# A change to a kernel

A Trainium2 kernel in Tile for eight cores. Each change is traced through the code before it is run; then its result is given, and at the end why.

## The inputs

From the reference program:

~~~python
D_MODEL = 1024
BATCH = 1
SEQ = 1024
DEPTH = 1
BRANCH_WIDTH = D_MODEL // 2
N_BRANCHES = 3
GM_CHUNK = 128
GM_GROUPS = 8
GM_GROUP_DIM = BRANCH_WIDTH // GM_GROUPS
DN_HEADS = 4
DN_HEAD_DIM = BRANCH_WIDTH // DN_HEADS
DN_CHUNK = 64
CONV_WIDTH = 4
SB_HEADS = 8
SB_HEAD_DIM = BRANCH_WIDTH // SB_HEADS
SB_BLOCK = 128
D_FF = 4 * D_MODEL
NORM_EPS = 1e-6
PROJ_SIZES = (BRANCH_WIDTH, BRANCH_WIDTH, BRANCH_WIDTH, BRANCH_WIDTH, BRANCH_WIDTH, BRANCH_WIDTH, DN_HEADS, DN_HEADS, BRANCH_WIDTH, BRANCH_WIDTH, BRANCH_WIDTH, N_BRANCHES * D_MODEL)
P_IN = 9 * BRANCH_WIDTH + 2 * DN_HEADS + N_BRANCHES * D_MODEL
kernel_name = "hybrid_gated_gmlp_deltanet_stickbreaking"
_drawn_inputs = setup_float32
def setup_float32(seed: int = 0) -> dict:
    key = jax.random.key(0)
    ks = jax.random.split(key, 16)
    f32 = jnp.float32
    nrm = lambda k, shp: jax.random.normal(k, shp, f32)
    x = nrm(ks[0], (BATCH, SEQ, D_MODEL))
    norm_g = 1.0 + 0.05 * nrm(ks[1], (DEPTH, 4, D_MODEL))
    w_in = nrm(ks[2], (DEPTH, D_MODEL, P_IN)) * D_MODEL ** -0.5
    b_in = 0.01 * nrm(ks[3], (DEPTH, P_IN))
    sgu_ln_g = 1.0 + 0.05 * nrm(ks[4], (DEPTH, BRANCH_WIDTH))
    sgu_ln_b = 0.01 * nrm(ks[5], (DEPTH, BRANCH_WIDTH))
    w_spatial = nrm(ks[6], (DEPTH, GM_GROUPS, GM_CHUNK, GM_CHUNK)) * GM_CHUNK ** -0.5
    b_spatial = 1.0 + 0.05 * nrm(ks[7], (DEPTH, GM_GROUPS, GM_CHUNK))
    conv_w = nrm(ks[8], (DEPTH, CONV_WIDTH, 3 * BRANCH_WIDTH)) * CONV_WIDTH ** -0.5
    a_log = jnp.log(jax.random.uniform(ks[9], (DEPTH, DN_HEADS), f32, 1.0, 16.0))
    dt = jnp.exp(jax.random.uniform(ks[10], (DEPTH, DN_HEADS), f32, float(np.log(1e-3)), float(np.log(1e-1))))
    dt_bias = dt + jnp.log(-jnp.expm1(-dt))
    dn_norm_g = 1.0 + 0.05 * nrm(ks[11], (DEPTH, DN_HEAD_DIM))
    w_branch = nrm(ks[12], (DEPTH, N_BRANCHES, BRANCH_WIDTH, D_MODEL)) * BRANCH_WIDTH ** -0.5
    w_out = nrm(ks[13], (DEPTH, D_MODEL, D_MODEL)) * D_MODEL ** -0.5
    w_ff1 = nrm(ks[14], (DEPTH, D_MODEL, D_FF)) * D_MODEL ** -0.5
    w_ff2 = nrm(ks[15], (DEPTH, D_FF, D_MODEL)) * D_FF ** -0.5
    return {"x": x, "norm_g": norm_g, "w_in": w_in, "b_in": b_in,
            "sgu_ln_g": sgu_ln_g, "sgu_ln_b": sgu_ln_b, "w_spatial": w_spatial, "b_spatial": b_spatial,
            "conv_w": conv_w, "a_log": a_log, "dt_bias": dt_bias, "dn_norm_g": dn_norm_g,
            "w_branch": w_branch, "w_out": w_out, "w_ff1": w_ff1, "w_ff2": w_ff2}
def setup_float32(seed=0):
    import zlib
    import numpy as np
    out = dict(_drawn_inputs(seed))
    spreads = {}
    factors = {'b_in': 4.605, 'sgu_ln_g': 4.056, 'sgu_ln_b': 8.0, 'b_spatial': 2.834, 'dn_norm_g': 2.815}
    for name, (base, spread) in spreads.items():
        noise = np.random.default_rng([zlib.crc32(name.encode()), seed]).standard_normal(out[name].shape)
        drawn = base * np.exp(spread * noise) if base else spread * noise
        out[name] = jnp.asarray(drawn.astype(out[name].dtype))
    for name, factor in factors.items():
        out[name] = (out[name] * factor).astype(out[name].dtype)
    return out
def setup_inputs():
    return {k: jnp.asarray(v).astype(jnp.bfloat16) for k, v in setup_float32(0).items()}
~~~

## The kernel

This version passes the check below.

~~~python
import numpy as np
import ml_dtypes
import concourse.bass as bass
import concourse.tile as tile
from concourse import mybir
BF = mybir.dt.bfloat16
F32 = mybir.dt.float32
AF = mybir.ActivationFunctionType
OP = mybir.AluOpType
AX = mybir.AxisListType
CORES = ("core_a", "core_b", "hbm")
GROUPS = [list(range(8))]
EPS = 1e-6
def input_shard_spec():
    return {
        "x": (None, CORES, None),
        "w_spatial": (None, CORES, None, None),
        "b_spatial": (None, CORES, None),
        "sgu_ln_g": (None, CORES),
        "sgu_ln_b": (None, CORES),
    }
def _consts():
    i = np.arange(128)
    ident = np.eye(128)
    up_incl = (i[:, None] <= i[None, :]) * 1.0
    up_strict = (i[:, None] < i[None, :]) * 1.0
    lo_strict = (i[:, None] > i[None, :]) * 1.0
    lo_incl = (i[:, None] >= i[None, :]) * 1.0
    ones = np.ones((128, 128))
    mats = [ident, up_incl, up_strict, lo_strict, lo_incl, ones]
    for b in range(7):
        jj, ii = i[:, None], i[None, :]
        m = ((jj >> (b + 1)) == (ii >> (b + 1))) & (((ii >> b) & 1) == 1) & (((jj >> b) & 1) == 0)
        mats.append(m * 1.0)
    cb = np.concatenate(mats, axis=1).astype(np.float32)
    eh = np.zeros((128, 128), np.float32)
    for r in range(8):
        for p in range(128):
            if r // 2 == p // 32:
                eh[r, p] = 1.0 / 128
    cf = np.concatenate([up_incl, ones, eh], axis=1).astype(np.float32)
    return cb, cf
def kernel(tc, ins, outs):
    nc = tc.nc
    x, norm_g, w_in, b_in = ins["x"], ins["norm_g"], ins["w_in"], ins["b_in"]
    out = outs[0]
    cb_np, cf_np = _consts()
    cb_d = nc.inline_tensor(cb_np.astype(ml_dtypes.bfloat16), name="cstb")
    cf_d = nc.inline_tensor(cf_np, name="cstf")
    pid = nc.sync.partition_id()
    head = pid // 2
    half = pid % 2
    pidv = nc.vector.partition_id()
    headv = pidv // 2
    import contextlib
    with contextlib.ExitStack() as es:
        cp = es.enter_context(tc.sbuf_pool(name="cp", bufs=1))
        wp = es.enter_context(tc.sbuf_pool(name="wring", bufs=5))
        tp = es.enter_context(tc.sbuf_pool(name="tmp", bufs=2))
        ps = es.enter_context(tc.psum_pool(name="ps", bufs=1))
        def T(shape, dt=BF, name=None, **k):
            return cp.tile(shape, dt, name=name, **k)
        def bank(i, dt=F32):
            return ps.tile([128, 512 if dt == F32 else 1024], dt, name=f"B{i}", tag=f"B{i}")
        phases = {}
        marks = []
        def late(i):
            tc.add_manual_dep(i.ins, marks[0].ins.name, mybir.DependencyInfo(mybir.DependencyClass.NoSync, mybir.DependencyReason.DATA), reason="not before its operands are loaded")
        def A(ph, o, i, f, **k):
            r = nc.scalar.activation(o, i, f, **k)
            phases.setdefault(ph, []).append(r)
            return r
        def qt(shape, dt, name, tag="qa", bufs=4):
            return tp.tile(shape, dt, name=name, tag=tag, bufs=bufs)
        wv = w_in[0].rearrange("(kt p) c -> p kt c", p=128)
        bi = b_in[0]
        ld = nc.sync.dma_start
        ls = nc.scalar.dma_start
        cb = T([128, cb_np.shape[1]], name="cb")
        cf = T([128, cf_np.shape[1]], F32, name="cf")
        g0c = T([128, 8], name="g0c")
        g2c = T([128, 8], name="g2c")
        xo = T([128, 1024], name="xo")
        wtm = T([128, 8, 136], name="wtm", tag="wtm")
        wg = [T([128, 8, 128], name=f"wg{g}", tag=f"wg{g}") for g in range(4)]
        wz = T([128, 8, 64], name="wz")
        wg.append(wz)
        def sec(dst, off, w, idx, mul):
            ld(out=dst, in_=wv[:, :, bass.ds(idx * mul + off, w)])
        nc.scalar.dma_start(out=cb[:, 0:128], in_=cb_d[:, 0:128])
        nc.scalar.dma_start(out=g0c[:], in_=norm_g[0, 0].rearrange("(kt p) -> p kt", p=128))
        ld(out=xo[:], in_=x[0])
        bcol = T([128, 5], name="bcol")
        pidp = nc.scalar.partition_id()
        headp = pidp // 2
        sec(wtm[:, :, 0:64], 512, 64, pid, 64)
        sec(wtm[:, :, 64:128], 4104, 64, pid, 64)
        ld(out=wtm[:, :, 128:136], in_=wv[:, :, 3072:3080])
        sec(wg[0][:], 1024, 128, head, 128)
        sec(wg[1][:], 1536, 128, head, 128)
        sec(wg[2][:, :, 0:64], 3080, 64, pid, 64)
        sec(wg[2][:, :, 64:128], 2048, 64, pid, 64)
        sec(wg[3][:, :, 0:64], 3592, 64, pid, 64)
        sec(wg[3][:, :, 64:128], 0, 64, pid, 64)
        sec(wz[:], 2560, 64, pid, 64)
        brow = T([1, 136], name="brow")
        ls(out=brow[:, 0:64], in_=bi[bass.ds(pidp * 64 + 512, 64)].unsqueeze(0))
        ls(out=brow[:, 64:128], in_=bi[bass.ds(pidp * 64 + 4104, 64)].unsqueeze(0))
        ls(out=brow[:, 128:136], in_=bi[3072:3080].unsqueeze(0))
        def cbm(k):
            return cb[:, k * 128:(k + 1) * 128]
        ident, up_incl, up_strict, lo_strict, lo_incl, ones = [cbm(k) for k in range(6)]
        lev = [cbm(6 + b) for b in range(7)]
        Uf, onesf, eh = cf[:, 0:128], cf[:, 128:256], cf[:, 256:384]
        ones1 = cb[0:1, 5 * 128:6 * 128]
        junk = T([128, 1024], name="junk")
        mhalf = T([128, 1], F32, name="mhalf")
        nc.vector.memset(mhalf[:], -0.5)
        def powm(o, i, cols):
            nc.gpsimd.tensor_tensor(o, i, mhalf[:].to_broadcast([128, cols]) if cols > 1 else mhalf[:], OP.pow)
        def rstd(o, i, scale):
            nc.vector.tensor_scalar(o, i, scale, EPS, OP.mult, OP.add)
            powm(o, o, 1)
        ssx = T([128, 1], F32, name="ssx")
        nc.scalar.activation(junk[:], xo[:], AF.Square, accum_out=ssx[:])
        rstd(ssx[:], ssx[:], 1.0 / 1024)
        xn = T([128, 1024], name="xn", tag="nwT")
        nc.vector.tensor_scalar(xn[:], xo[:], ssx[:], None, OP.mult)
        hTo = [T([128, 512], name=f"hTo{i}") for i in range(2)]
        hTT = [T([128, 8, 512], name=f"hT{i}", tag=f"hT{i}") for i in range(2)]
        allst = T([128, 8, 48], F32, name="allst")
        yr = [T([128, 512], name=f"yr{b}") for b in range(3)]
        ssr = T([8, 128], F32, name="ssr")
        cc_cm = tc.collective(replica_groups=GROUPS, shared_outs=[hTT[0][:], hTT[1][:], allst[:], yr[0][:], yr[1][:], yr[2][:], ssr[:]], sems=6)
        cc = cc_cm.__enter__()
        inc_h = [None] * 2
        for i in range(2):
            p = bank(i, BF)
            for k in range(4):
                kk = i * 4 + k
                nc.tensor.transpose(p[:, k * 128:(k + 1) * 128], xn[:, kk * 128:(kk + 1) * 128], ident)
            nc.vector.tensor_mul(hTo[i][:].rearrange("p (a b) -> p a b", a=4), p[:, 0:512].rearrange("p (a b) -> p a b", a=4),
                                 g0c[:, i * 4:i * 4 + 4].unsqueeze(2).to_broadcast([128, 4, 128]))
            inc_h[i] = cc.remote_dma_broadcast_einops(hTT[i][:], hTo[i][:], remote_sem=cc.sems[4 + i], repeat="R p f -> S p R f")
        dtb = T([128, 1], name="dtb")
        alg = T([128, 1], name="alg")
        ls(out=cf[:], in_=cf_d[:, :])
        ls(out=cb[:, 128:], in_=cb_d[:, 128:])
        ls(out=dtb[:], in_=ins["dt_bias"][0, bass.ds(headp, 1)].partition_broadcast(128))
        ls(out=alg[:], in_=ins["a_log"][0, bass.ds(headp, 1)].partition_broadcast(128))
        for (off, idx, mul, w, p0, c) in [(1024, headp, 128, 128, 0, 0), (1536, headp, 128, 128, 0, 1),
                                          (3080, pidp, 64, 64, 0, 2), (2048, pidp, 64, 64, 64, 2),
                                          (3592, pidp, 64, 64, 0, 3), (0, pidp, 64, 64, 64, 3),
                                          (2560, pidp, 64, 64, 0, 4)]:
            ls(out=bcol[p0:p0 + w, c:c + 1], in_=bi[bass.ds(idx * mul + off, w)].unsqueeze(1))
        cwq = T([128, 4], name="cwq")
        cwk = T([128, 4], name="cwk")
        cwv = T([128, 4], name="cwv")
        cw = ins["conv_w"][0].rearrange("j c -> c j")
        ls(out=cwq[:], in_=cw[bass.ds(headp * 128, 128), :])
        ls(out=cwk[:], in_=cw[bass.ds(headp * 128 + 512, 128), :])
        ls(out=cwv[64:128, :], in_=cw[bass.ds(pidp * 64 + 1024, 64), :])
        dng = T([64, 1], name="dng")
        ld(out=dng[:], in_=ins["dn_norm_g"][0, bass.ds(half * 64, 64)].unsqueeze(1))
        wsp = T([128, 128], name="wsp")
        ld(out=wsp[:], in_=ins["w_spatial"][0, 0])
        bsp = T([1, 128], name="bsp")
        ld(out=bsp[:], in_=ins["b_spatial"][0, 0].unsqueeze(0))
        lng = T([128, 1], name="lng")
        ld(out=lng[64:128, :], in_=ins["sgu_ln_g"][0].unsqueeze(1))
        lnb = T([128, 64], name="lnb")
        ld(out=lnb[:], in_=ins["sgu_ln_b"][0].partition_broadcast(128))
        ld(out=g2c[:], in_=norm_g[0, 2].rearrange("(kt p) -> p kt", p=128))
        bgate = T([6, 512], name="bgate")
        ld(out=bgate[:], in_=bi[4616:7688].rearrange("(a b) -> a b", a=6))
        for i in range(2):
            cc.wait_inc(cc.sems[4 + i], inc_h[i], acquire=[hTT[i][:]])
        wgate = []
        for c in range(6):
            w = wp.tile([128, 8, 512], BF, name="wr", tag="wr")
            if c == 0:
                nc.vector.tensor_copy(w[0:1, 0, 0:1], hTT[0][0:1, 0, 0:1])
            ld(out=w[:], in_=wv[:, :, 4616 + c * 512:4616 + (c + 1) * 512])
            wgate.append(w)
        dq = T([128, 4, 128], name="dq")
        dk = T([128, 4, 128], name="dk")
        dv = T([128, 4, 64], name="dv")
        for (d, c, p0, w) in ((dq, cwq, 0, 128), (dk, cwk, 0, 128), (dv, cwv, 64, 64)):
            for j in range(4):
                nc.gpsimd.tensor_scalar(d[p0:p0 + w, j, :], ident[p0:p0 + w, p0:p0 + w], c[p0:p0 + w, j:j + 1], 1.0, OP.mult, OP.mult)
        av = T([128, 8, 64], F32, name="av")
        cv = T([128, 8, 64], name="cv")
        bd = T([128, 8, 8], F32, name="bd")
        stat = T([128, 8, 6], F32, name="stat")
        for n in range(8):
            p = bank([2, 3, 6, 7][n % 4])
            for k in range(8):
                nc.tensor.matmul(p[:, 0:136], lhsT=hTT[k // 4][:, n, (k % 4) * 128:(k % 4) * 128 + 128], rhs=wtm[:, k, :], start=(k == 0), stop=False)
            nc.tensor.matmul(p[:, 0:136], lhsT=ones1, rhs=brow[:], start=False, stop=True)
            A(0, av[:, n, :], p[:, 0:64], AF.Gelu)
            mk = nc.vector.tensor_copy(bd[:, n, :], p[:, 128:136])
            nc.vector.tensor_copy(cv[:, n, :], p[:, 64:128])
            marks.append(mk)
        beta = T([128, 8], F32, name="beta")
        dec = T([128, 8], F32, name="dec")
        nc.vector.tensor_copy(dec[:].unsqueeze(2), bd[:, :, bass.ds(headv + 4, 1)])
        nc.vector.tensor_copy(beta[:].unsqueeze(2), bd[:, :, bass.ds(headv, 1)])
        A(0, beta[:], beta[:], AF.Tanh, scale=0.5)
        nc.vector.tensor_scalar(beta[:], beta[:], 0.5, 0.5, OP.mult, OP.add)
        sm = T([128, 8], F32, name="sm")
        g8 = T([128, 8], F32, name="g8")
        al = T([128, 1], F32, name="al")
        nc.vector.tensor_scalar(dec[:], dec[:], dtb[:], None, OP.add)
        nc.vector.scalar_tensor_tensor(sm[:], dec[:], -1.0, dec[:], OP.mult, OP.min)
        A(1, sm[:], sm[:], AF.Exp)
        A(1, al[:], alg[:], AF.Exp)
        A(2, sm[:], sm[:], AF.Ln, bias=1.0)
        nc.vector.tensor_scalar(al[:], al[:], -1.0, None, OP.mult)
        nc.vector.scalar_tensor_tensor(g8[:], dec[:], 0.0, sm[:], OP.max, OP.add)
        nc.vector.tensor_scalar(g8[:], g8[:], al[:], None, OP.mult)
        pg = bank(2)
        nc.tensor.matmul(pg[:, 0:8], lhsT=Uf, rhs=g8[:], start=True, stop=True, skip_group_check=True)
        nc.tensor.matmul(pg[:, 8:16], lhsT=onesf, rhs=g8[:], start=True, stop=True, skip_group_check=True)
        gc = T([128, 16], F32, name="gc")
        nc.vector.tensor_copy(gc[:], pg[:, 0:16])
        eg = T([128, 8], F32, name="eg")
        et = T([128, 8], F32, name="et")
        egl = T([128, 8], F32, name="egl")
        nc.vector.tensor_sub(et[:], gc[:, 8:16], gc[:, 0:8])
        A(3, eg[:], gc[:, 0:8], AF.Exp)
        A(3, egl[:], gc[:, 8:16], AF.Exp)
        A(3, et[:], et[:], AF.Exp)
        for n in range(8):
            nc.vector.bn_stats(stat[:, n, :], av[:, n, :])
        inc_st = cc.remote_dma_broadcast_einops(allst[:], stat[:].rearrange("p a b -> p (a b)"), remote_sem=cc.sems[0], repeat="R p f -> S p R f")
        pT = [T([128, 1027], name=f"pT{g}", tag=f"pT{g}") for g in range(2)]
        pT2 = T([128, 1027], name="pT2", tag="pT2")
        cqT = T([64, 1024], name="cqT", tag="cqT")
        ckT = T([64, 1024], name="ckT", tag="ckT")
        uT = T([128, 1024], name="uT", tag="uT")
        zT = T([64, 1024], name="zT", tag="zT")
        for t in (pT[0], pT[1], pT2):
            nc.vector.memset(t[:, 0:3], 0.0)
        gi = [0]
        zbs = []
        def mmgroup(g, th):
            M = 128 if g < 4 else 64
            sl = slice(th * 512, th * 512 + 512)
            sl3 = slice(th * 512 + 3, th * 512 + 515)
            p = bank(4 + gi[0] % 2)
            gi[0] += 1
            for k in range(8):
                nc.tensor.matmul(p[0:M, :].rearrange("p (a b) -> p a b", a=4), lhsT=wg[g][:, k, :], rhs=hTT[k // 4][:, th * 4:th * 4 + 4, (k % 4) * 128:(k % 4 + 1) * 128],
                                 start=(k == 0), stop=(k == 7))
            if g < 2:
                nc.scalar.activation(pT[g][:, sl3], p[:], AF.Identity, bias=bcol[:, g:g + 1])
            elif g == 2:
                nc.vector.tensor_scalar(pT2[64:128, sl3], p[64:128], bcol[64:128, 2:3], None, OP.add)
                nc.vector.tensor_scalar(cqT[:, sl], p[0:64], bcol[0:64, 2:3], 0.125, OP.add, OP.mult)
            elif g == 3:
                nc.vector.tensor_scalar(ckT[:, sl], p[0:64], bcol[0:64, 3:4], None, OP.add)
                nc.vector.tensor_scalar(uT[64:128, sl], p[64:128], bcol[64:128, 3:4], None, OP.add)
            else:
                zb = qt([64, 512], F32, "zb")
                nc.vector.tensor_scalar(zb[:], p[0:64], bcol[0:64, 4:5], None, OP.add)
                zbs.append(zb)
        for g in (0, 1, 2):
            mmgroup(g, 0)
        DT = T([128, 8, 128], name="DT", tag="DT")
        for hh in range(2):
            s = slice(hh * 4, hh * 4 + 4)
            gb = qt([128, 4, 128], F32, "gb")
            nc.gpsimd.tensor_copy(gb[:], g8[:, s].unsqueeze(2).to_broadcast([128, 4, 128]))
            p = bank(2 + hh)
            for j in range(4):
                nc.tensor.matmul(p[:, j * 128:(j + 1) * 128], lhsT=gb[:, j, :], rhs=Uf, start=True, stop=True, skip_group_check=True)
            dif = qt([128, 4, 128], F32, "dif")
            for j in range(4):
                n = hh * 4 + j
                nc.vector.tensor_scalar(dif[:, j, :], p[:, j * 128:(j + 1) * 128], gc[:, n:n + 1], 0.0, OP.subtract, OP.min)
            A(3, DT[:, s, :], dif[:], AF.Exp)
            nc.gpsimd.tensor_mul(DT[:, s, :], DT[:, s, :], up_incl.unsqueeze(1).to_broadcast([128, 4, 128]))
        chT = T([128, 8, 4, 128], name="chT", tag="chT")
        kbt = T([128, 8, 128], name="kbt", tag="kbt")
        ktt = T([128, 8, 128], name="ktt")
        vbt = T([128, 8, 64], name="vbt")
        AT = T([128, 8, 128], name="AT", tag="AT")
        QKT = T([128, 8, 128], name="QKT")
        ssk = T([128, 8, 2], F32, name="ssk")
        scv = T([128, 6, 8], F32, name="scv")
        Ms = {}
        def conv(th):
            b0 = 2 * th
            s = slice(th * 4, th * 4 + 4)
            cs = tp.tile([128, 4, 320], BF, name="cs", tag="cs", bufs=2)
            for j4 in range(4):
                n = th * 4 + j4
                p = bank(b0 + j4 % 2)
                for (c0, c1, src, dd, p0) in ((0, 128, pT[0], dq, 0), (128, 256, pT[1], dk, 0), (256, 320, pT2, dv, 64)):
                    for j in range(4):
                        nc.tensor.matmul(p[:, c0:c1], lhsT=src[p0:128, n * 128 + j:n * 128 + j + 128], rhs=dd[p0:128, j, :], start=(j == 0), stop=(j == 3), skip_group_check=True)
                t = qt([128, 320], F32, "cth", "cth", 2)
                A(3, t[:], p[:, 0:320], AF.Tanh, scale=0.5)
                nc.vector.scalar_tensor_tensor(cs[:, j4, :], t[:], 1.0, p[:, 0:320], OP.add, OP.mult)
                sq = qt([128, 128], BF, "sq", "sq", 2)
                for a in range(2):
                    nc.vector.scalar_tensor_tensor(sq[:], cs[:, j4, a * 128:(a + 1) * 128], 0.25, cs[:, j4, a * 128:(a + 1) * 128], OP.mult, OP.mult, accum_out=ssk[:, n, a:a + 1])
            r = ssk[:, s, :]
            nc.vector.tensor_scalar(r, r, EPS, None, OP.add)
            powm(r.rearrange("p a b -> p (a b)"), r.rearrange("p a b -> p (a b)"), 8)
            v = [scv[:, i, s] for i in range(6)]
            nc.vector.tensor_scalar(v[0], ssk[:, s, 1], 0.5, None, OP.mult)
            nc.vector.tensor_scalar(v[2], ssk[:, s, 0], 0.5 * 128 ** -0.5, None, OP.mult)
            nc.vector.tensor_mul(v[1], v[0], beta[:, s])
            nc.vector.tensor_mul(v[3], v[2], eg[:, s])
            nc.vector.tensor_mul(v[4], v[1], eg[:, s])
            nc.vector.tensor_mul(v[5], v[0], et[:, s])
            bc = lambda a, w: a.unsqueeze(2).to_broadcast([128, 4, w])
            tk = tp.tile([128, 4, 4, 128], BF, name="tk", tag="tk", bufs=1)
            qq, k2, v2 = cs[:, :, 0:128], cs[:, :, 128:256], cs[:, :, 256:320]
            for i, src in enumerate((k2, k2, qq, qq)):
                nc.vector.tensor_mul(tk[:, :, i, :], src, bc(v[i], 128))
            for pr in range(2):
                pp = bank(b0 + pr, BF)
                for j2 in range(2):
                    for j in range(4):
                        q = j2 * 4 + j
                        nc.tensor.transpose(pp[:, q * 128:(q + 1) * 128], tk[:, pr * 2 + j2, j, :], ident)
                n0 = th * 4 + pr * 2
                nc.scalar.copy(chT[:, n0:n0 + 2].rearrange("p a b c -> p (a b c)"), pp[:])
            pa, pq = bank(b0), bank(b0 + 1)
            for j in range(4):
                n = th * 4 + j
                nc.tensor.matmul(pa[:, j * 128:(j + 1) * 128], lhsT=chT[:, n, 0, :], rhs=chT[:, n, 1, :], start=True, stop=True, skip_group_check=True)
            for j in range(4):
                n = th * 4 + j
                nc.tensor.matmul(pq[:, j * 128:(j + 1) * 128], lhsT=chT[:, n, 0, :], rhs=chT[:, n, 2, :], start=True, stop=True, skip_group_check=True)
            nc.vector.tensor_mul(AT[:, s, :], pa[:].rearrange("p (a b) -> p a b", a=4), DT[:, s, :])
            nc.vector.tensor_mul(QKT[:, s, :], pq[:].rearrange("p (a b) -> p a b", a=4), DT[:, s, :])
            for b in range(7):
                m = tp.tile([128, 4, 128], BF, name="Ms", tag=f"Ms{th}", bufs=2)
                nc.gpsimd.tensor_mul(m[:], AT[:, s, :], lev[b].unsqueeze(1).to_broadcast([128, 4, 128]))
                Ms[th, b] = m
                if b == 1:
                    nc.gpsimd.tensor_mul(kbt[:, s, :], k2, bc(v[4], 128))
                if b == 2:
                    nc.gpsimd.tensor_mul(ktt[:, s, :], k2, bc(v[5], 128))
                if b == 3:
                    nc.vector.scalar_tensor_tensor(vbt[:, s, :], v2, 0.5, bc(beta[:, s], 64), OP.mult, OP.mult)
        Xs = [T([128, 4, 128], name=f"X{h}") for h in range(2)]
        Ys = [T([128, 4, 128], name=f"Y{h}") for h in range(2)]
        idb = ident.unsqueeze(1).to_broadcast([128, 4, 128])
        def level(h, b):
            sz = 1 << b
            X, Y, M = Xs[h], Ys[h], Ms[h, b]
            pt = bank(2 * h)
            for j in range(4):
                nc.tensor.matmul(pt[:, j * 128:(j + 1) * 128], lhsT=M[:, j, :], rhs=(X[:, j, :] if b else ident), start=True, stop=True, skip_group_check=True)
            pt3 = pt[:].rearrange("p (a b) -> p a b", a=4)
            if b == 0:
                nc.vector.tensor_sub(X[:], idb, pt3)
                nc.gpsimd.tensor_sub(Y[:], idb, M[:])
                return
            Tt = qt([128, 4, 128], BF, "Tt", f"Tt{h}", 1)
            nc.scalar.copy(Tt[:], pt3)
            pxy = bank(2 * h + 1)
            v4 = lambda t, w: t[:].rearrange("p c (g two s) -> p c g two s", two=2, s=sz)[:, :, :, w, :]
            po = lambda a, j: pxy[:, a * 256 + j * 64:a * 256 + (j + 1) * 64].rearrange("p (g s) -> p g s", s=sz)
            pall = lambda a: pxy[:, a * 256:(a + 1) * 256].rearrange("p (c g s) -> p c g s", c=4, s=sz)
            if b < 6:
                for j in range(4):
                    nc.tensor.matmul(po(0, j), lhsT=Y[:, j, :], rhs=v4(Tt, 0)[:, j], start=True, stop=True, skip_group_check=True)
            for j in range(4):
                nc.tensor.matmul(po(1, j), lhsT=Tt[:, j, :], rhs=v4(Y, 1)[:, j], start=True, stop=True, skip_group_check=True)
            if b < 6:
                nc.vector.tensor_sub(v4(X, 0), v4(X, 0), pall(0))
            nc.vector.tensor_sub(v4(Y, 1), v4(Y, 1), pall(1))
        nwT = T([128, 8, 128], name="nwT", tag="nwT")
        def nw(h):
            p = bank(2 * h)
            for j in range(4):
                nc.tensor.matmul(p[:, j * 128:(j + 1) * 128], lhsT=kbt[:, h * 4 + j, :], rhs=Ys[h][:, j, :], start=True, stop=True, skip_group_check=True)
            nc.scalar.activation(nwT[:, h * 4:h * 4 + 4, :], p[:].rearrange("p (a b) -> p a b", a=4), AF.Copy, scale=-1.0)
        Sf = T([128, 64], F32, name="Sf")
        dng2 = T([64, 1], F32, name="dng2")
        yb = T([64, 1024], name="yb", tag="wg1")
        ssb = T([1, 1024], F32, name="ssb", tag="x1")
        Sb = [None]
        def step(n):
            h, j = divmod(n, 4)
            p = bank(0)
            nc.tensor.matmul(p[:, 0:64], lhsT=Ys[h][:, j, :], rhs=vbt[:, n, :], start=True, stop=(n == 0), skip_group_check=True)
            if n:
                nc.tensor.matmul(p[:, 0:64], lhsT=nwT[:, n, :], rhs=Sb[0][:], start=False, stop=True, skip_group_check=True)
            vn = tp.tile([128, 64], BF, name="vn", tag="vn")
            nc.vector.tensor_copy(vn[:], p[:, 0:64])
            Sn = None
            if n < 7:
                nc.tensor.matmul(p[:, 64:128], lhsT=ktt[:, n, :], rhs=vn[:], start=True, stop=True, skip_group_check=True)
                Sn = tp.tile([128, 64], BF, name="Sn", tag="Sn")
                if n:
                    nc.vector.scalar_tensor_tensor(Sn[:], Sf[:], egl[:, n:n + 1], p[:, 64:128], OP.mult, OP.add)
                    nc.vector.scalar_tensor_tensor(Sf[:], Sf[:], egl[:, n:n + 1], p[:, 64:128], OP.mult, OP.add)
                else:
                    nc.vector.tensor_copy(Sn[:], p[:, 64:128])
                    nc.vector.tensor_copy(Sf[:], p[:, 64:128])
            po = bank(1)
            osl = po[0:64, 0:128]
            if n:
                nc.tensor.matmul(osl, lhsT=Sb[0][:], rhs=chT[:, n, 3, :], start=True, stop=False, skip_group_check=True)
            nc.tensor.matmul(osl, lhsT=vn[:], rhs=QKT[:, n, :], start=(n == 0), stop=True, skip_group_check=True)
            Sb[0] = Sn
            sl = slice(n * 128, n * 128 + 128)
            osq = tp.tile([64, 128], BF, name="osq", tag="osq")
            nc.scalar.activation(osq[:], osl, AF.Square)
            nc.tensor.matmul(po[0:1, 128:256], lhsT=ones[0:64, 0:1], rhs=osq[:], start=True, stop=True, skip_group_check=True)
            nc.vector.scalar_tensor_tensor(yb[:, sl], osl, dng2[:], zT[:, sl], OP.mult, OP.mult)
            nc.scalar.copy(ssb[:, sl], po[0:1, 128:256])
        conv(0)
        for g in (0, 1, 2):
            mmgroup(g, 1)
        conv(1)
        for th in range(2):
            mmgroup(3, th)
        for b in range(7):
            for h in range(2):
                level(h, b)
        for h in range(2):
            nw(h)
        late(nc.vector.tensor_scalar(dng2[:], dng[:], 0.5, None, OP.mult))
        for th in range(2):
            mmgroup(4, th)
        for th in range(2):
            zt = qt([64, 512], F32, "zt")
            A(5, zt[:], zbs[th][:], AF.Tanh, scale=0.5)
            nc.vector.scalar_tensor_tensor(zT[:, th * 512:(th + 1) * 512], zt[:], 1.0, zbs[th][:], OP.add, OP.mult)
        for n in range(8):
            step(n)
        osb = T([64, 1024], name="osb", tag="wg0")
        zi = [0]
        zrow = T([1, 64], name="zrow")
        nc.vector.memset(zrow[:], 0.0)
        def zbank():
            zi[0] += 1
            return bank(4 + zi[0] % 2)
        def attention(th):
            nb = 4 * (th + 1)
            tend = 512 * (th + 1)
            ph = 3 if th else 5
            ng = nb // 4
            rt = [T([128, 4, 512], F32, name=f"at{i}", tag=f"s{i if th else 1}") for i in range(ng)]
            et_ = [T([128, 4, 512], F32, name=f"ae{i}", tag=f"s{2 + i if th else 3}") for i in range(ng)]
            info = []
            for b in reversed(range(nb)):
                t0 = max(128 * b, 512 * th)
                N = tend - t0
                r, e = rt[b // 4][:, b % 4, 0:N], et_[b // 4][:, b % 4, 0:N]
                p = zbank()
                nc.tensor.matmul(p[:, 0:N], lhsT=ckT[:, b * 128:(b + 1) * 128], rhs=cqT[:, t0:tend], start=True, stop=True)
                nc.scalar.activation(r, p[:, 0:N], AF.Relu, scale=-1.0, bias=40.0)
                A(ph, e, r, AF.Exp, scale=-1.0, bias=40.0)
                info.append((b, t0, N, r, e))
            lbs = {}
            o = None
            for (b, t0, N, r, e) in info:
                diag = 128 * b >= 512 * th
                A(ph + 1, e, e, AF.Ln, bias=1.0)
                lb = tp.tile([128, 512], BF, name="lb", tag=f"lb{b}", bufs=1)
                if diag:
                    nc.gpsimd.tensor_mul(lb[:, 0:128], e[:, 0:128], up_strict)
                    if N > 128:
                        nc.gpsimd.tensor_copy(lb[:, 128:N], e[:, 128:N])
                else:
                    nc.gpsimd.tensor_copy(lb[:, 0:N], e)
                nc.gpsimd.tensor_add(r, r, e)
                lbs[b] = (lb, t0)
            for (b, t0, N, r, e) in info:
                diag = 128 * b >= 512 * th
                c = zbank()
                nmm = [(ones, lbs[bb][0], lbs[bb][1]) for bb in range(nb - 1, b, -1)]
                nmm.insert(0, (lo_strict, lbs[b][0], t0))
                for i, (l, rr, rt0) in enumerate(nmm):
                    nc.tensor.matmul(c[:, rt0 - t0:N], lhsT=l, rhs=rr[:, 0:tend - rt0], start=(i == 0), stop=(i == len(nmm) - 1), skip_group_check=True)
                nc.vector.tensor_add(r, r, c[:, 0:N])
                wt = et_[b // 4][:, b % 4, :].bitcast(BF)
                A(ph + 2, wt[:, 0:N], r, AF.Exp, scale=-1.0, bias=40.0)
                if diag:
                    nc.gpsimd.tensor_mul(wt[:, 0:128], wt[:, 0:128], up_strict)
                if o is None:
                    o = bank(6)
                    nc.tensor.matmul(o[0:64, :], lhsT=zrow[:], rhs=cqT[0:1, 0:512], start=True, stop=False, skip_group_check=True)
                c0 = t0 - 512 * th
                nc.tensor.matmul(o[0:64, c0:512], lhsT=cv[:, b, :], rhs=wt[:, 0:N], start=False, stop=(b == 0), skip_group_check=True)
            nc.vector.tensor_copy(osb[:, 512 * th:tend], o[0:64, :])
        attention(1)
        attention(0)
        gtt = [T([128, 2, 512], name=f"gt{b}", tag=f"pT{b}" if b < 2 else "pT2") for b in range(3)]
        for c in range(6):
            p = bank(7)
            for k in range(8):
                nc.tensor.matmul(p[:], lhsT=hTo[k // 4][:, (k % 4) * 128:(k % 4 + 1) * 128], rhs=wgate[c][:, k, :], start=(k == 0), stop=False)
            nc.tensor.matmul(p[:], lhsT=ident[0:6, c:c + 1].to_broadcast([6, 128]), rhs=bgate[:], start=False, stop=True)
            A([3, 3, 5, 5, 7, 7][c], gtt[c // 2][:, c % 2, :], p[:], AF.Tanh, scale=0.5)
        cc.wait_inc(cc.sems[0], inc_st, acquire=[allst[:]])
        WT = T([128, 128], name="WT")
        late(nc.gpsimd.tensor_mul(wsp[:], wsp[:], lo_incl))
        p = bank(2, BF)
        nc.tensor.transpose(p[:, 0:128], wsp[:], ident)
        nc.vector.tensor_copy(WT[:], p[:, 0:128])
        BA = T([128, 128], F32, name="BA")
        p = bank(3)
        nc.tensor.matmul(p[64:128, 0:128], lhsT=lnb[:], rhs=WT[:], start=True, stop=False)
        nc.tensor.matmul(p[64:128, 0:128], lhsT=ones1[:, 0:64], rhs=bsp[:], start=False, stop=True)
        nc.vector.tensor_copy(BA[64:128], p[64:128, 0:128])
        mv = T([128, 8, 2], F32, name="mv")
        rl = T([128, 8], F32, name="rl")
        vh = T([128, 8, 64], name="vh")
        agg = qt([128, 8, 8, 6], F32, "agg", "qb", 1)
        nc.gpsimd.tensor_copy(agg[:], allst[:].rearrange("p r (n s) -> p n r s", n=8))
        for n in range(8):
            nc.vector.bn_aggr(mv[:, n, :], agg[:, n].rearrange("p r s -> p (r s)"))
        nc.vector.tensor_scalar(rl[:], mv[:, :, 1], EPS, None, OP.add)
        powm(rl[:], rl[:], 8)
        for n in range(8):
            nc.vector.tensor_scalar(vh[:, n, :], av[:, n, :], mv[:, n, 0:1], rl[:, n:n + 1], OP.subtract, OP.mult)
        t1s = tp.tile([128, 1024], F32, name="t1s", tag="tk", bufs=1)
        ya = T([128, 1024], name="ya", tag="wg2")
        A(3.5, uT[64:128, :], uT[64:128, :], AF.Gelu)
        for hh in range(2):
            p = bank(2 + hh)
            for j in range(4):
                nc.tensor.matmul(p[64:128, j * 128:(j + 1) * 128], lhsT=vh[:, hh * 4 + j, :], rhs=WT[:], start=True, stop=True, skip_group_check=True)
            t1 = t1s[:, hh * 512:(hh + 1) * 512]
            nc.vector.scalar_tensor_tensor(t1[64:128].rearrange("p (a b) -> p a b", a=4), p[64:128].rearrange("p (a b) -> p a b", a=4), lng[64:128, 0:1],
                                           BA[64:128].unsqueeze(1).to_broadcast([64, 4, 128]), OP.mult, OP.add)
            nc.vector.tensor_mul(ya[64:128, hh * 512:(hh + 1) * 512], t1[64:128], uT[64:128, hh * 512:(hh + 1) * 512])
        wbr = [None] * 3
        for b in (0, 2, 1):
            w = wp.tile([128, 4, 1024], BF, name="wr", tag="wr")
            src = ins["w_branch"][0, b].rearrange("(r q c) d -> r c q d", r=8, q=4, c=16)
            for r in range(8):
                ld(out=w[16 * r:16 * r + 16], in_=src[r])
            wbr[b] = w
        g1b = T([128, 1024], name="g1b", tag="wtm")
        g3b = T([128, 1024], name="g3b", tag="wg3")
        ld(out=g1b[:], in_=norm_g[0, 1].partition_broadcast(128))
        ld(out=g3b[:], in_=norm_g[0, 3].partition_broadcast(128))
        wout = []
        for c in range(2):
            w = T([128, 8, 512], name=f"wo{c}", tag=f"hT{c}")
            ld(out=w[:], in_=ins["w_out"][0].rearrange("(kt p) c -> p kt c", p=128)[:, :, c * 512:(c + 1) * 512])
            wout.append(w)
        wf1, wf2 = [], []
        SL = {2: 1, 3: 3, 4: 0, 5: 2}
        for c in range(8):
            w = T([128, 8, 512], name=f"wf{c}", tag=f"s{SL[c]}") if c in SL else wp.tile([128, 8, 512], BF, name="wr", tag="wr")
            ld(out=w[:], in_=ins["w_ff1"][0].rearrange("(kt p) c -> p kt c", p=128)[:, :, c * 512:(c + 1) * 512])
            wf1.append(w)
        sqd = T([128, 1], F32, name="sqd")
        nc.vector.memset(sqd[:], 1.0)
        A(9, sqd[:], sqd[:], AF.Sqrt)
        pat = "R (q c) (S t) -> S (R c) (q t)"
        sz_ = dict(q=4, c=16, t=128)
        inc_a = cc.remote_dma_broadcast_einops(yr[0][:], ya[64:128, :], remote_sem=cc.sems[1], rearrange=pat, sizes=sz_)
        inc_c = cc.remote_dma_broadcast_einops(yr[2][:], osb[:], remote_sem=cc.sems[2], rearrange=pat, sizes=sz_)
        inc_b = cc.remote_dma_broadcast_einops(yr[1][:], yb[:], remote_sem=cc.sems[3], rearrange=pat, sizes=sz_)
        inc_b += cc.remote_dma_broadcast_einops(ssr[:], ssb[:], remote_sem=cc.sems[3], rearrange="R p (S t) -> S (R p) t")
        cc.wait_inc(cc.sems[1], inc_a, acquire=[yr[0][:]])
        cc.wait_inc(cc.sems[2], inc_c, acquire=[yr[2][:]])
        cc.wait_inc(cc.sems[3], inc_b, acquire=[yr[1][:], ssr[:]])
        cc_cm.__exit__(None, None, None)
        FT = {1: "hT0", 3: "hT1"}
        for c in range(8):
            w = T([128, 4, 1024], name=f"wf2{c}", tag=FT[c]) if c in FT else wp.tile([128, 4, 1024], BF, name="wr", tag="wr")
            ld(out=w[:], in_=ins["w_ff2"][0, c * 512:(c + 1) * 512, :].rearrange("(kt p) c -> p kt c", p=128))
            wf2.append(w)
        p = bank(0)
        nc.tensor.matmul(p[:, 0:128], lhsT=eh[0:8, :], rhs=ssr[:], start=True, stop=True)
        rsb = T([128, 128], F32, name="rsb")
        nc.vector.tensor_scalar(rsb[:], p[:, 0:128], EPS, None, OP.add)
        A(9, rsb[:], rsb[:], AF.Sqrt)
        nc.vector.reciprocal(rsb[:], rsb[:])
        ybn = qt([128, 4, 128], BF, "ybn", "Tt0", 1)
        nc.vector.tensor_mul(ybn[:], yr[1][:].rearrange("p (q t) -> p q t", q=4), rsb[:].unsqueeze(1).to_broadcast([128, 4, 128]))
        lhs = [yr[0][:].rearrange("p (q t) -> p q t", q=4), ybn[:], yr[2][:].rearrange("p (q t) -> p q t", q=4)]
        mx = T([128, 1024], name="mx", tag="cqT")
        prev = [None, None]
        for b in (0, 2, 1):
            for c in range(2):
                p = bank({0: 4, 2: 2, 1: 6}[b] + c)
                for q in range(4):
                    nc.tensor.matmul(p[:], lhsT=lhs[b][:, q, :], rhs=wbr[b][:, q, c * 512:(c + 1) * 512], start=(q == 0), stop=(q == 3))
                m = qt([128, 512], F32, "m")
                nc.vector.scalar_tensor_tensor(m[:], gtt[b][:, c, :], 1.0, p[:], OP.add, OP.mult)
                if prev[c] is not None:
                    dst = mx[:, c * 512:(c + 1) * 512] if b == 1 else m[:]
                    nc.vector.tensor_add(dst, prev[c][:], m[:])
                prev[c] = m
        mxT = T([128, 8, 128], name="mxT", tag="ckT")
        for c in range(2):
            p = bank(c, BF)
            for k in range(4):
                nc.tensor.transpose(p[:, k * 128:(k + 1) * 128], mx[:, c * 512 + k * 128:c * 512 + (k + 1) * 128], ident)
            nc.scalar.activation(mxT[:, c * 4:c * 4 + 4, :].rearrange("p a b -> p (a b)"), p[:, 0:512], AF.Copy, scale=0.5)
        pm = [bank(4), bank(5)]
        for c in range(2):
            for k in range(8):
                nc.tensor.matmul(pm[c][:], lhsT=mxT[:, k, :], rhs=wout[c][:, k, :], start=(k == 0), stop=(k == 7))
        s2 = T([128, 8], F32, name="sms")
        def sumsq(pp, col):
            for c in range(2):
                nc.scalar.activation(junk[:, c * 512:(c + 1) * 512], pp[c], AF.Square, accum_out=s2[:, col + c:col + c + 1])
            nc.vector.tensor_add(s2[:, col:col + 1], s2[:, col:col + 1], s2[:, col + 1:col + 2])
        sumsq([pm[0][:], pm[1][:]], 0)
        rstd(s2[:, 0:1], s2[:, 0:1], 1.0 / 1024)
        x1 = T([128, 1024], F32, name="x1", tag="x1")
        x1b = T([128, 1024], name="x1b", tag="uT")
        h2T = T([128, 8, 128], name="h2T", tag="kbt")
        for c in range(2):
            sl = slice(c * 512, c * 512 + 512)
            t = qt([128, 512], F32, "t3")
            nc.vector.scalar_tensor_tensor(t[:], pm[c][:], s2[:, 0:1], g1b[:, sl], OP.mult, OP.mult)
            nc.vector.tensor_add(x1b[:, sl], t[:], xo[:, sl])
            nc.gpsimd.tensor_add(x1[:, sl], t[:], xo[:, sl])
            p = bank(c, BF)
            for k in range(4):
                nc.tensor.transpose(p[:, k * 128:(k + 1) * 128], x1b[:, c * 512 + k * 128:c * 512 + (k + 1) * 128], ident)
            nc.vector.tensor_mul(h2T[:, c * 4:c * 4 + 4, :], p[:, 0:512].rearrange("p (a b) -> p a b", a=4), g2c[:, c * 4:c * 4 + 4].unsqueeze(2).to_broadcast([128, 4, 128]))
        f1T = T([128, 32, 128], name="f1T", tag="chT")
        pf = [bank(6), bank(7)]
        def ff2(c):
            for jj in range(4):
                kk = c * 4 + jj
                for c2 in range(2):
                    nc.tensor.matmul(pf[c2][:], lhsT=f1T[:, kk, :], rhs=wf2[c][:, jj, c2 * 512:(c2 + 1) * 512], start=(kk == 0), stop=(kk == 31))
        for c in range(8):
            p = bank(c % 4)
            for jj in range(4):
                for k in range(8):
                    nc.tensor.matmul(p[:, jj * 128:(jj + 1) * 128], lhsT=wf1[c][:, k, jj * 128:(jj + 1) * 128], rhs=h2T[:, k, :], start=(k == 0), stop=(k == 7), skip_group_check=True)
            rl1 = qt([128, 512], BF, "rl1", f"Tt{c % 2}", 1)
            nc.scalar.activation(rl1[:], p[:], AF.Relu)
            nc.vector.tensor_mul(f1T[:, c * 4:c * 4 + 4, :].rearrange("p a b -> p (a b)"), rl1[:], rl1[:])
            if c:
                ff2(c - 1)
            if c == 1:
                sumsq([x1[:, 0:512], x1[:, 512:1024]], 2)
                nc.vector.tensor_scalar(s2[:, 2:3], s2[:, 2:3], 1.0 / 1024, EPS, OP.mult, OP.add)
                nc.vector.reciprocal(s2[:, 2:3], s2[:, 2:3])
                nc.vector.scalar_tensor_tensor(s2[:, 3:4], s2[:, 2:3], 1.0 / 1024, s2[:, 2:3], OP.mult, OP.mult)
        ff2(7)
        sumsq([pf[0][:], pf[1][:]], 4)
        nc.vector.tensor_scalar(s2[:, 4:5], s2[:, 4:5], s2[:, 3:4], EPS, OP.mult, OP.add)
        powm(s2[:, 4:5], s2[:, 4:5], 1)
        nc.vector.tensor_mul(s2[:, 4:5], s2[:, 4:5], s2[:, 2:3])
        fo = T([128, 1024], name="fo", tag="zT")
        for c in range(2):
            sl = slice(c * 512, c * 512 + 512)
            t2 = qt([128, 512], F32, "t2")
            nc.vector.scalar_tensor_tensor(t2[:], pf[c][:], s2[:, 4:5], g3b[:, sl], OP.mult, OP.mult)
            nc.vector.tensor_add(fo[:, sl], t2[:], x1[:, sl])
        allo = [wp.tile([128, 8, 512], BF, name="wr", tag="wr") for _ in range(2)]
        with tc.collective(replica_groups=GROUPS, shared_outs=[a[:] for a in allo], sems=2) as cc:
            for c in range(2):
                inc = cc.remote_dma_broadcast_einops(allo[c][:], fo[:, c * 512:(c + 1) * 512], remote_sem=cc.sems[c], repeat="R p f -> S p R f")
                cc.wait_inc(cc.sems[c], inc, acquire=[allo[c][:]])
                nc.sync.dma_start(out=out[0].rearrange("(r p) d -> p r d", p=128)[:, :, c * 512:(c + 1) * 512], in_=allo[c][:])
        pk = sorted(phases)
        for a, b in zip(pk, pk[1:]):
            for i2 in phases[b]:
                for i1 in phases[a]:
                    tc.add_manual_dep(i2.ins, i1.ins.name, mybir.DependencyInfo(mybir.DependencyClass.NoSync, mybir.DependencyReason.DATA), reason="act table phase")
~~~

## The check

Each version is built for the chip and then run in the instruction-level simulator with its race detector on. The run must end, and the outputs must be finite and agree with the reference within bounds. A version can fail by a data race, a semaphore race, a deadlock, NaN or inf, wrong values, a read of memory that it has not written, or a refusal by the build. The simulator fills memory that was never written with NaN and refuses most reads of bytes that still belong to an earlier tile. Tile gives a tile its slot at its first write; tiles of one tag take their slots in the order in which the code first writes them, while other ready work may be reordered; a deadlock over slots is found when the kernel is built.

## Change 1, to the kernel above

~~~diff
--- before.py
+++ after.py
@@ -414,7 +414,7 @@
             osq = tp.tile([64, 128], BF, name="osq", tag="osq")
             nc.scalar.activation(osq[:], osl, AF.Square)
             nc.tensor.matmul(po[0:1, 128:256], lhsT=ones[0:64, 0:1], rhs=osq[:], start=True, stop=True, skip_group_check=True)
-            nc.vector.scalar_tensor_tensor(yb[:, sl], osl, dng2[:], zT[:, sl], OP.mult, OP.mult)
+            nc.vector.tensor_scalar(yb[:, sl], osl, dng2[:], None, OP.mult)
             nc.scalar.copy(ssb[:, sl], po[0:1, 128:256])
         conv(0)
         for g in (0, 1, 2):
@@ -430,10 +430,6 @@
         late(nc.vector.tensor_scalar(dng2[:], dng[:], 0.5, None, OP.mult))
         for th in range(2):
             mmgroup(4, th)
-        for th in range(2):
-            zt = qt([64, 512], F32, "zt")
-            A(5, zt[:], zbs[th][:], AF.Tanh, scale=0.5)
-            nc.vector.scalar_tensor_tensor(zT[:, th * 512:(th + 1) * 512], zt[:], 1.0, zbs[th][:], OP.add, OP.mult)
         for n in range(8):
             step(n)
         osb = T([64, 1024], name="osb", tag="wg0")
@@ -443,7 +439,8 @@
         def zbank():
             zi[0] += 1
             return bank(4 + zi[0] % 2)
-        def attention(th):
+        at = {}
+        def att_z(th):
             nb = 4 * (th + 1)
             tend = 512 * (th + 1)
             ph = 3 if th else 5
@@ -454,36 +451,39 @@
             for b in reversed(range(nb)):
                 t0 = max(128 * b, 512 * th)
                 N = tend - t0
-                r, e = rt[b // 4][:, b % 4, 0:N], et_[b // 4][:, b % 4, 0:N]
+                z, e = rt[b // 4][:, b % 4, 0:N], et_[b // 4][:, b % 4, 0:N]
                 p = zbank()
                 nc.tensor.matmul(p[:, 0:N], lhsT=ckT[:, b * 128:(b + 1) * 128], rhs=cqT[:, t0:tend], start=True, stop=True)
-                nc.scalar.activation(r, p[:, 0:N], AF.Relu, scale=-1.0, bias=40.0)
-                A(ph, e, r, AF.Exp, scale=-1.0, bias=40.0)
-                info.append((b, t0, N, r, e))
+                nc.vector.tensor_scalar(z, p[:, 0:N], -40.0, None, OP.max)
+                A(ph, e, z, AF.Exp, scale=-1.0)
+                info.append((b, t0, N, z, e))
+            at[th] = (info, et_)
+        def att_c(th):
+            nb = 4 * (th + 1)
+            tend = 512 * (th + 1)
+            ph = 3 if th else 5
+            info, et_ = at[th]
             lbs = {}
             o = None
-            for (b, t0, N, r, e) in info:
+            for (b, t0, N, z, e) in info:
                 diag = 128 * b >= 512 * th
                 A(ph + 1, e, e, AF.Ln, bias=1.0)
                 lb = tp.tile([128, 512], BF, name="lb", tag=f"lb{b}", bufs=1)
+                eng = nc.vector if (not diag and b % 2) else nc.gpsimd
+                eng.tensor_add(lb[:, 0:N], z, e)
                 if diag:
-                    nc.gpsimd.tensor_mul(lb[:, 0:128], e[:, 0:128], up_strict)
-                    if N > 128:
-                        nc.gpsimd.tensor_copy(lb[:, 128:N], e[:, 128:N])
-                else:
-                    nc.gpsimd.tensor_copy(lb[:, 0:N], e)
-                nc.gpsimd.tensor_add(r, r, e)
+                    nc.gpsimd.tensor_mul(lb[:, 0:128], lb[:, 0:128], up_strict)
                 lbs[b] = (lb, t0)
-            for (b, t0, N, r, e) in info:
+            for (b, t0, N, z, e) in info:
                 diag = 128 * b >= 512 * th
                 c = zbank()
                 nmm = [(ones, lbs[bb][0], lbs[bb][1]) for bb in range(nb - 1, b, -1)]
                 nmm.insert(0, (lo_strict, lbs[b][0], t0))
                 for i, (l, rr, rt0) in enumerate(nmm):
                     nc.tensor.matmul(c[:, rt0 - t0:N], lhsT=l, rhs=rr[:, 0:tend - rt0], start=(i == 0), stop=(i == len(nmm) - 1), skip_group_check=True)
-                nc.vector.tensor_add(r, r, c[:, 0:N])
+                nc.vector.tensor_add(z, e, c[:, 0:N])
                 wt = et_[b // 4][:, b % 4, :].bitcast(BF)
-                A(ph + 2, wt[:, 0:N], r, AF.Exp, scale=-1.0, bias=40.0)
+                A(ph + 2, wt[:, 0:N], z, AF.Exp, scale=-1.0)
                 if diag:
                     nc.gpsimd.tensor_mul(wt[:, 0:128], wt[:, 0:128], up_strict)
                 if o is None:
@@ -492,15 +492,27 @@
                 c0 = t0 - 512 * th
                 nc.tensor.matmul(o[0:64, c0:512], lhsT=cv[:, b, :], rhs=wt[:, 0:N], start=False, stop=(b == 0), skip_group_check=True)
             nc.vector.tensor_copy(osb[:, 512 * th:tend], o[0:64, :])
-        attention(1)
-        attention(0)
         gtt = [T([128, 2, 512], name=f"gt{b}", tag=f"pT{b}" if b < 2 else "pT2") for b in range(3)]
-        for c in range(6):
+        def gate(c):
             p = bank(7)
             for k in range(8):
                 nc.tensor.matmul(p[:], lhsT=hTo[k // 4][:, (k % 4) * 128:(k % 4 + 1) * 128], rhs=wgate[c][:, k, :], start=(k == 0), stop=False)
             nc.tensor.matmul(p[:], lhsT=ident[0:6, c:c + 1].to_broadcast([6, 128]), rhs=bgate[:], start=False, stop=True)
-            A([3, 3, 5, 5, 7, 7][c], gtt[c // 2][:, c % 2, :], p[:], AF.Tanh, scale=0.5)
+            A([3, 3, 3, 5, 5, 5][c], gtt[c // 2][:, c % 2, :], p[:], AF.Tanh, scale=0.5)
+        att_z(1)
+        for c in range(3):
+            gate(c)
+        att_c(1)
+        att_z(0)
+        for c in range(3, 6):
+            gate(c)
+        for th in range(2):
+            zt = qt([64, 512], F32, "zt")
+            A(5, zt[:], zbs[th][:], AF.Tanh, scale=0.5)
+            sl = slice(th * 512, th * 512 + 512)
+            nc.vector.scalar_tensor_tensor(zT[:, sl], zt[:], 1.0, zbs[th][:], OP.add, OP.mult)
+            nc.vector.tensor_mul(yb[:, sl], yb[:, sl], zT[:, sl])
+        att_c(0)
         cc.wait_inc(cc.sems[0], inc_st, acquire=[allst[:]])
         WT = T([128, 128], name="WT")
         late(nc.gpsimd.tensor_mul(wsp[:], wsp[:], lo_incl))
@@ -534,6 +546,11 @@
             nc.vector.scalar_tensor_tensor(t1[64:128].rearrange("p (a b) -> p a b", a=4), p[64:128].rearrange("p (a b) -> p a b", a=4), lng[64:128, 0:1],
                                            BA[64:128].unsqueeze(1).to_broadcast([64, 4, 128]), OP.mult, OP.add)
             nc.vector.tensor_mul(ya[64:128, hh * 512:(hh + 1) * 512], t1[64:128], uT[64:128, hh * 512:(hh + 1) * 512])
+        wout = []
+        for c in range(2):
+            w = T([128, 8, 512], name=f"wo{c}", tag=f"hT{c}")
+            ld(out=w[:], in_=ins["w_out"][0].rearrange("(kt p) c -> p kt c", p=128)[:, :, c * 512:(c + 1) * 512])
+            wout.append(w)
         wbr = [None] * 3
         for b in (0, 2, 1):
             w = wp.tile([128, 4, 1024], BF, name="wr", tag="wr")
@@ -545,11 +562,6 @@
         g3b = T([128, 1024], name="g3b", tag="wg3")
         ld(out=g1b[:], in_=norm_g[0, 1].partition_broadcast(128))
         ld(out=g3b[:], in_=norm_g[0, 3].partition_broadcast(128))
-        wout = []
-        for c in range(2):
-            w = T([128, 8, 512], name=f"wo{c}", tag=f"hT{c}")
-            ld(out=w[:], in_=ins["w_out"][0].rearrange("(kt p) c -> p kt c", p=128)[:, :, c * 512:(c + 1) * 512])
-            wout.append(w)
         wf1, wf2 = [], []
         SL = {2: 1, 3: 3, 4: 0, 5: 2}
         for c in range(8):
~~~

### Trace

1. Hunks in order.
 - `step`: `yb[:, sl]` (tag wg1) becomes `osl * dng2`, with no `zT` factor.
 - The `zt`/`zT` loop leaves its place before the steps.
 - `attention` splits into `att_z` and `att_c`, passing data through dict `at`. Tags s0..s3 and lb0..lb7 and banks 4, 5, 6 stay; the softplus form changes.
 - `gate(c)` on bank 7 is interleaved with attention, with new phase numbers; `gtt` has tags pT0, pT1, pT2.
 - The `zt` loop returns before `att_c(0)`, with an in-place multiply on `yb`.
 - The `wout` loads (tags hT0, hT1) move ahead of the `wbr` loads.

2. Does `yb` keep its value? The old product was `osl * dng2 * zT`. The new step writes `osl * dng2` for columns n*128 to n*128+128, n = 0, 3, 7 giving 0:128, 384:512, 896:1024, so all 1024 columns are written. The later loop does `nc.vector.tensor_mul(yb[:, sl], yb[:, sl], zT[:, sl])` for 0:512 and 512:1024, once each. The sender `inc_b = cc.remote_dma_broadcast_einops(yr[1][:], yb[:], ...)` stands after it in the code, so Tile's tracked dependency puts it after the multiply. The cost is one more bf16 rounding. `ssb` comes from `osq`, which never held `zT`. The new `tensor_scalar` takes one PSUM input and an F32 `[64,1]` scalar at partition 0, which is legal. In the multiply both SBUF inputs start at partition 0, so the quadrant hazard the Trainium skill gives under Two Vector instructions with no wait between them does not arise.

3. Could a held `zb` lose its slot in the qa ring of 4? The qa first writes run gb, dif, gb, dif, zb0, zb1, zt0, zt1, then m. Between `mmgroup(4, ...)` and the moved loop, `step` uses vn, Sn, osq, and attention uses s and lb tags only, so no qa tile is inserted. zb0 and zb1 keep their slots until zt0 and zt1 take the other two. `zT` is first written in this loop and read only by the `yb` multiply; `fo` with tag zT comes much later.

4. Is the new attention algebra equal? Old: r = max(40-x, 0), e = exp(40-r) = exp(min(x,40)), Ln gives softplus(x), and r+e = 40 + softplus(-x). The final exponent is 40 - r - c = -softplus(-x) - c. New: z = max(x,-40), e = exp(-z), Ln(1+e) = softplus(-z), lb = z + e = softplus(z). Then `nc.vector.tensor_add(z, e, c[:, 0:N])` and `AF.Exp, scale=-1.0` give exp(-softplus(-z) - c). For x = 0 both give lb = 0.693 and exponent -0.693 - c. The largest exp is e^40, about 2.4e17, the same ceiling as before and finite in fp32. For x = -20, -20 + 20.000000002 leaves a rounding error near 2e-6 where 2e-9 is due, negligible even when summed over 1024 columns. The values agree.

5. Does `wt` overwrite `e` too soon? `wt` bitcasts the same row of `et_`, and its first N bf16 values cover bytes of e. The readers of e after its in-place Ln are the lb add and the `tensor_add(z, e, c)`; both, like the Ln itself, precede the `wt` write in code. That activation also reads z, which the add produces, so the data chain itself orders the add before it. The activation's input z lies in another tile (s0/s1 against s2/s3).

6. lb masking: diagonal blocks write `lb[:, 0:N]` on GpSimd, then multiply 0:128 by `up_strict` in place. Two consecutive GpSimd instructions touch the same partitions and Tile tracks the dependency. For th=1, b=7: t0 = 896, N = 128; b=4: t0 = 512, N = 512; b=3: not diagonal, t0 = 512, N = 512, odd so VectorE. The matmul reads `rr[:, 0:tend - rt0]`, for b=7 exactly 128 columns and for b=4 512, all written. Every operand is SBUF for GpSimd; the max and the c add, which touch PSUM, are on VectorE with one PSUM input each.

7. Slots of s and lb. th=1 uses s0, s1 for z and s2, s3 for e; th=0 uses s1 and s3. `att_z(0)` is called after `att_c(1)` in code, so every accessor of the earlier s1 and s3 tiles is recorded before the new tile's first write. lb0..lb3 are rewritten in `att_c(0)` likewise. The wf1 tiles with tags s1, s3, s0, s2 follow `att_c(0)`.

8. Banks. `zbank` alternates 4 and 5: `att_z(1)` takes 8, `att_c(1)` 8, `att_z(0)` 4, `att_c(0)` 4, each evacuated by VectorE without needing a later bank. Bank 6 holds one `o` at a time: the first ends with its copy to `osb[:, 512:1024]`, code before the second. Bank 7 serves gates 0..5 in order; gate 3 needs only gate 2's Tanh to release it.

9. Can the phase edges close a cycle? Phase 3 now holds the exps of `eg`, `egl` and `et`, the DT and conv activations, the eight exps of `att_z(1)`, and gates 0..2. Gates 0 and 1 write pT0, gate 2 pT1; those slots wait for the conv matmuls, which need only phase 3 Tanhs of conv itself. Phase 3.5 is the Gelu on `uT`, produced by `mmgroup(3, ...)`. Phase 4 is the Ln of th=1. Phase 5 holds the th=1 final exps, the exps of `att_z(0)`, gates 3..5, and both zt Tanhs. The `att_z(0)` exps wait for the th=1 final exps through s3, within the same phase, which has no edges inside it. Phases 6 and 7 hold only `att_c(0)`. No earlier phase needs a later one: gate 4, formerly phase 7, feeds nothing in phase 6. Steps formerly waited for phase 5 through `zT`; that wait is gone and they become freer.

10. Weight ring and sync queue. wr has 5 slots; wgate[5] waits for gate 0's matmuls, whose operands (hTo, wgate[0], bgate) are loaded ahead of it. wbr tiles take the slots of wgate[1], [2], [3] in order. The moved `wout` loads wait for the last readers of hTT, namely `mmgroup(4, 1)`. That group needs wz, hTT, and bank 4/5 and qa slots, none supplied by a later sync DMA. Gates read hTo, not hTT. So a `wout` load standing before wbr on the queue cannot block its own release. hTT was received by `wait_inc` on sems 4 and 5 before any use, and no later send targets it. wf2 tags hT0 and hT1 still follow `wout`.

11. Names: `at` is filled by `att_z(th)` before `att_c(th)` reads it; `gtt` is created before `gate` runs; `sl` inside `step` and `mmgroup` is local. No tile grows, so the space total is unchanged. c=3 writes `gtt[1][:, 1]` and c=5 `gtt[2][:, 1]`, so all six halves are filled before the branch mix.

12. Weighing: no fault was found. The riskiest new access is the in-place use of `yb` long after the steps, closed by the send standing after `nc.vector.tensor_mul(yb[:, sl], yb[:, sl], zT[:, sl])`; next is the phase 3/5 regrouping, closed by the dependency list in step 9. The residual doubt is the scheduler's slot order. The forecast is that the check will be passed.

Verdict before the run: it passes the check (chance of passing: 87 in 100).

### Result

The version passed the check.

## Why change 1 passed

A near version read memory that it had not written, or went out of bounds:

~~~text
concourse.bass_interp.WorkerFailure: Worker process crashed during simulation: 1 (exit code 1), 2 (exit code 1), 3 (exit code 1), 4 (exit code 1), 5 (exit code 1), 6 (exit code 1), 7 (exit code 1), 8 (exit code 1)
Worker 1 raised RuntimeError: Attempt to read data for sbuf tensor zT_390 (id: 71) accessed memory that's uninitialized
(The other workers' errors are in this exception's `raised`, and on stderr.)
~~~

From that version to this one:

~~~diff
--- before.py
+++ after.py
@@ -433,7 +433,4 @@
         for n in range(8):
             step(n)
-            if n % 4 == 3:
-                sl = slice((n - 3) * 128, (n + 1) * 128)
-                nc.vector.tensor_mul(yb[:, sl], yb[:, sl], zT[:, sl])
         osb = T([64, 1024], name="osb", tag="wg0")
         zi = [0]
@@ -513,5 +510,7 @@
             zt = qt([64, 512], F32, "zt")
             A(5, zt[:], zbs[th][:], AF.Tanh, scale=0.5)
-            nc.vector.scalar_tensor_tensor(zT[:, th * 512:(th + 1) * 512], zt[:], 1.0, zbs[th][:], OP.add, OP.mult)
+            sl = slice(th * 512, th * 512 + 512)
+            nc.vector.scalar_tensor_tensor(zT[:, sl], zt[:], 1.0, zbs[th][:], OP.add, OP.mult)
+            nc.vector.tensor_mul(yb[:, sl], yb[:, sl], zT[:, sl])
         att_c(0)
         cc.wait_inc(cc.sems[0], inc_st, acquire=[allst[:]])
~~~

The rule comes from the code and the message: for most reads, the bytes of a tile that an instruction reads must be written, in code order, before that instruction.

The change is most exposed at `zT`. The old `step` read `zT[:, sl]`, with `zT` filled before the steps. The passing version fills it only after gates 3 to 5. It survives because `step` now writes `osl` times `dng2` without `zT`, and because the multiply stands in the same trip directly after `nc.vector.scalar_tensor_tensor(zT[:, sl], ...)`. Trip 0 fills and uses columns 0:512, trip 1 columns 512:1024. The eight steps have already written all of `yb`, and its broadcast comes later.

The near version had the same late fill, but its multiply stood in the step loop, at n = 3 (columns 0:512) and n = 7 (512:1024). Its `zT` writes came after that in the code, so no earlier write existed for the read to depend on, and all eight workers crashed. The one message quoted names `zT_390` as uninitialized but not the instruction. The removed multiply is the only printed reader of `zT` ahead of its writes. The two hunks differ only in where the multiply stands and in the name `sl`.

The pass shows nothing about a chip.

The trace in hindsight. The forecast was right. Step 3 decided it: `zT` "is first written in this loop and read only by the `yb` multiply", which is exactly the order the near version lacked. Step 2 supplied the other half, that all 1024 columns of `yb` exist before the multiply. Step 12 ranked the in-place use of `yb` as the riskiest new access, whereas the near run shows that multiply's read of `zT` to be the exposed one; the trace had closed that too, in step 3. The recounts hold: 8, 8, 4 and 4 `zbank` calls, 128 columns for block 7, `wgate[5]` behind gate 0. The doubt over slot order and the phase edges is settled for the build and simulator.

To carry over. When a tile's fill is moved later in the code, find every reader of that tile and check that each stands after the fill covering its columns, including a reader placed inside an earlier loop.
